# A change to a kernel

A Trainium2 kernel in raw Bass. Each change is traced through the code before it is run; then its result is given, and at the end why.

## The inputs

From the reference program:

~~~python
D_MODEL = 1024
BATCH = 1
SEQ = 256
DEPTH = 2
SSM_GROUPS = 32
SSM_GROUP_CH = 16
SSM_WIDTH = SSM_GROUPS * SSM_GROUP_CH
SSM_STATE = 64
DT_MIN = 0.001
DT_MAX = 0.1
N_HEADS = 8
HEAD_DIM = 64
ATTN_WIDTH = N_HEADS * HEAD_DIM
MOBA_BLOCK = 256
MOBA_TOPK = 3
Q_BLOCK = 128
ROPE_THETA = 10000.0
D_IN = SSM_WIDTH + 3 * ATTN_WIDTH + 2 * D_MODEL
N_GROUPS = 4
EXPERTS_PER_GROUP = 8
N_EXPERTS = N_GROUPS * EXPERTS_PER_GROUP
EXPERT_TOPK = 2
D_EXPERT = 512
EXPERT_ROWS = 256
NORM_EPS = 1e-6
kernel_name = "hybrid_s5_moba_hmoe_trunk"
~~~

The reference program's inputs, by name, type and shape:

~~~text
x: float32 [1, 256, 1024]
norm1_g: float32 [2, 1024]
w_in: float32 [2, 1024, 4096]
ssm_a_re: float32 [2, 32, 64]
ssm_a_im: float32 [2, 32, 64]
ssm_log_dt: float32 [2, 32]
ssm_b_re: float32 [2, 32, 64, 16]
ssm_b_im: float32 [2, 32, 64, 16]
ssm_c_re: float32 [2, 32, 16, 64]
ssm_c_im: float32 [2, 32, 16, 64]
ssm_d: float32 [2, 512]
w_glu: float32 [2, 512, 2048]
q_norm_g: float32 [2, 64]
k_norm_g: float32 [2, 64]
w_attn: float32 [2, 512, 1024]
w_out: float32 [2, 1024, 1024]
norm2_g: float32 [2, 1024]
router_w_group: float32 [2, 1024, 4]
router_b_group: float32 [2, 4]
router_w_expert: float32 [2, 1024, 32]
router_b_expert: float32 [2, 32]
w_gate_up: float32 [2, 32, 1024, 1024]
w_down: float32 [2, 32, 512, 1024]
~~~

## The kernel

This version passes the check below. Parts that the changes do not touch are left out, as marked.

~~~python
import math
from contextlib import ExitStack
import numpy as np
import concourse.bass as bass
from concourse import mybir
F32 = mybir.dt.float32
I32 = mybir.dt.int32
U32 = mybir.dt.uint32
ALU = mybir.AluOpType
ACT = mybir.ActivationFunctionType
AX = mybir.AxisListType
P = 128
DEPTH = 2
D = 1024
SEQ = 256
NT = SEQ // P
KC = D // P
HEADS, HD = 8, 64
GROUPS, GCH, NSTATE = 32, 16, 64
TILES = GROUPS * NSTATE // P
QUADS = TILES // 4
HALF = SEQ // 2
# ... lines 23 to 27 left out
TRIO = 3
# ... lines 29 to 36 left out
FRONT_USES = 7
# ... lines 38 to 40 left out
ROUND15 = 1.5 * 2.0 ** 8
TWO_PI = 6.2831850
LOG2_E = 1.4426950408889634
# ... lines 44 to 49 stand in the diff
for _name, _n in (("ident", P), ("ones", P), ("upto", P), ("causal", P), ("rope_a", NT * HD),
                  ("rope_b", NT * HD), ("slot", SLOTS), ("lane", P), ("expert", EXPERTS), ("egroup", EXPERTS),
                  ("step", TW), ("ov_limit", EXTRA), ("ov_block", OV_BLOCKS),
# ... lines 53 to 58 left out
def constants():
# ... lines 60 to 64 left out
    col = np.arange(P)[None, :]
# ... lines 66 to 93 left out
    def add(self):
        self.n += 1
    def value(self):
        return self.start + self.n
    def next(self):
        self.add()
        return self.value()
    def close(self):
        assert self.n == self.per, (self.n, self.per)
def trunk(nc, x, norm1_g, w_in, ssm_a_re, ssm_a_im, ssm_log_dt, ssm_b_re, ssm_b_im, ssm_c_re, ssm_c_im,
# ... lines 104 to 109 left out
    def signal(name, times=1, start=0):
        sem = ctx.enter_context(nc.semaphore(name))
        per[sem.name], ahead[sem.name] = times, start
        return sem
    def at(sem, rnd, k):
        return rnd * per[sem.name] + k + ahead[sem.name]
    def counted(sem, rnd):
        return Counted(at(sem, rnd, 0), per[sem.name])
    ps = ctx.enter_context(nc.psum_tensor("ps", [P, 8, 512], F32))[:]
    xs = sb("xs", NT * D).rearrange("p (t d) -> p t d", t=NT)
    hT_all = sb("hT", KC * SEQ)
    hT = hT_all.rearrange("p (k s) -> p k s", k=KC)
# ... lines 122 to 138 left out
    carry = sb("carry", 4 * TILES).rearrange("p (r i) -> p r i", r=4)
    gain2 = sb("gain2", KC)
    ssq, std, rstd, rstd_half = (sb(n, NT) for n in ("ssq", "std", "rstd", "rstd_half"))
# ... lines 142 to 163 left out
    def const(name):
        a, b = CONST[name]
        return cst[:, a:b]
# ... lines 167 to 172 left out
    def wide_slot(i):
        return slot_cols(i).rearrange("p (k n) -> p k n", n=D)
# ... lines 175 to 180 left out
    a_ = region(4 * SLOT)
# ... lines 182 to 186 left out
    a_ = region(4 * SLOT)
    pre = a_(2048).rearrange("p (v i t) -> p v i t", v=4, i=4)
    post = a_(2048).rearrange("p (v i t) -> p v i t", v=4, i=4)
    wst = a_(1024).rearrange("p (v i t) -> p v i t", v=2, i=4)
    y1, y2, y3 = a_(128), a_(128), a_(128)
# ... lines 192 to 197 left out
    vtok = vtok_cols.rearrange("p (t n) -> p t n", t=NT)
# ... lines 199 to 205 left out
    a_ = region(7 * SLOT)
    uT = a_(1024).rearrange("p (q s) -> p q s", q=QUADS)
# ... lines 208 to 214 left out
    oT = hT[:, 0:4]
    a_ = region(9 * SLOT)
    b_lhs_cols = a_(2048)
# ... lines 218 to 223 stand in the diff
    c_raw = b_lhs_cols[:, 512:1024].rearrange("p (r q s) -> p r q s", r=2, q=QUADS)
    a_ = region(10 * SLOT)
    xT = a_(1024).rearrange("p (k s) -> p k s", k=KC)
# ... lines 227 to 236 left out
    a_ = region(8 * SLOT)
# ... lines 238 to 248 left out
    front_used = signal("front_used", FRONT_USES)
# ... lines 250 to 256 left out
    u_mm, uT_ready, k_mm = (signal(n) for n in ("u_mm", "uT_ready", "k_mm"))
    q_raw, k_raw, v_raw = (signal(n, 2) for n in ("q_raw", "k_raw", "v_raw"))
# ... lines 259 to 261 left out
    qk_turned, qT_ready, kT_ready = signal("qk_turned", 2), signal("qT_ready", 2), signal("kT_ready", 2)
    scored, maxed, exped = signal("scored", 3), signal("maxed", 3), signal("exped", 16)
# ... lines 264 to 269 stand in the diff
    ya_mm, mixed = signal("ya_mm", 3), signal("mixed", 4)
    mixT_mm, mixT_act, mixT_dve = signal("mixT_mm", 4), signal("mixT_act", 2), signal("mixT_dve", 2)
    wo_done, x_mid, x_sum, x_new = signal("wo_done", 3), signal("x_mid", 4), signal("x_sum", 4), signal("x_new", 4)
    vec_mm, vec_ready = signal("vec_mm"), signal("vec_ready")
# ... lines 274 to 276 left out
    bt_mm, ct_mm, b_ready, c_ready = signal("bt_mm"), signal("ct_mm"), signal("b_ready", 4), signal("c_ready", 3)
    logits_mm, group_max, group_exp, top_diff, top_exp = (signal(n, k) for n, k in (
        ("logits_mm", 1), ("group_max", 1), ("group_exp", 2), ("top_diff", 1), ("top_exp", 1)))
    assigned, pos_mm, spared, routed, ov_listed = (signal(n) for n in ("assigned", "pos_mm", "spared", "routed", "ov_listed"))
# ... lines 281 to 287 stand in the diff
            s[n] = signal(prefix + n, gathers)
        for n in ("gathered", "xT"):
            s[n] = signal(prefix + n, 2 * gathers)
        for n in ("back", "tanh", "silu", "h", "ffT_mm", "backT_mm", "ffT", "backT", "y0_mm", "y0", "y1"):
# ... lines 292 to 299 stand in the diff
        return ap.unsqueeze(axis).to_broadcast([P] + list(shape))
    win_d = w_in.rearrange("l (k p) n -> l p k n", p=P)
# ... lines 302 to 306 left out
    U0, V0, GS, GA = 0, D, 2 * D, 3 * D
# ... lines 308 to 315 left out
    def _(sp):
        sp.dma_start(xs, x.rearrange("o (t p) d -> p (o t) d", p=P)).then_inc(x_in, 16)
        sp.dma_start(cst, consts).then_inc(const_in, 16)
        for l in range(DEPTH):
            one_layer = bass.ds(l, 1)
            def load_rows(i, w, k, c):
                sp.dma_start(wide_slot(i), flat(w[one_layer, :, k:k + 4, c:c + D])).then_inc(landed[i], 16)
# ... lines 323 to 327 left out
            def load_expert(i, index):
                sp.dma_start(wide_slot(i), expert_part(index, i)).then_inc(landed[i], 16)
# ... lines 330 to 384 left out
            with sp.If(most > 0):
# ... lines 386 to 389 left out
                with sp.Fori(0, OV_PAIRS) as i:
                    sp.wait_ge(ov_used, at(ov_used, l, i * 3))
                    for e in range(2):
                        expert = sp.value_load(ov_ids[0:1, bass.ds(i * 2 + e, 1)], min_val=0, max_val=EXPERTS - 1)
                        for part in range(3):
                            slot = TRIO * part + e
                            sp.dma_start(wide_slot(slot), expert_part(l * EXPERTS + expert, slot)).then_inc(ov_landed, 16)
                sp.wait_ge(ov_used, at(ov_used, l, 3 * OV_PAIRS))
                sp.sem_inc(settled, 1)
            with sp.Else():
                sp.sem_inc(ov_landed, per[ov_landed.name])
            sp.nop()
            with sp.Fori(1, UNITS - 1) as u:
                for part in range(3):
                    sp.wait_ge(unit_used, at(unit_used, l, u * 3 + (part - 2)))
                    sp.sem_inc(settled, 1)
                    for e in range(TRIO):
                        load_expert(TRIO * part + e, l * EXPERTS + u * TRIO + e)
            for part in range(3):
                sp.wait_ge(unit_used, at(unit_used, l, 3 * (UNITS - 2) + part + 1))
                sp.sem_inc(settled, 1)
                for e in range(2):
                    load_expert(TRIO * part + e, l * EXPERTS + TRIO * (UNITS - 1) + e)
        for half in range(2):
# ... lines 414 to 418 left out
    def _(pe):
        def norm(n):
            for k in range(KC):
                if n and k % 4 == 0:
                    pe.wait_ge(x_new, at(x_new, n - 1, 2 * (k // 4 + 1)))
                if n and k == 0:
                    pe.wait_ge(vec_ready, at(vec_ready, n, 1))
                for t in range(NT):
                    mm = pe.transpose(ps[:, k // 2, (k % 2) * SEQ + t * P:(k % 2) * SEQ + (t + 1) * P],
                                      xs[:, t, k * P:(k + 1) * P], const("ident"))
                if k % 2:
                    mm.then_inc(hT_mm, 1)
        def setup_vectors(n):
            pe.wait_ge(rows_in, at(rows_in, n, per[rows_in.name]))
# ... lines 433 to 439 stand in the diff
            for r in range(2):
                for q in range(QUADS):
# ... lines 442 to 447 stand in the diff
                for q in range(QUADS):
                    mm = pe.transpose(ps[:, 2 + r, q * P:(q + 1) * P],
                                      c_exp[:, r, q].rearrange("p g s -> p (g s)"), const("ident"))
            mm.then_inc(ct_mm, 1)
        pe.sem_inc(unit_used, ahead[unit_used.name])
        pe.sem_inc(ov_used, ahead[ov_used.name])
# ... lines 454 to 457 left out
        for l in range(DEPTH):
            def weights(i, turn):
                pe.wait_ge(landed[i], at(landed[i], l, 16 * (turn + 1)))
            def project_u():
                for k in range(KC):
                    pe.wait_ge(hT_ready, at(hT_ready, l, k + 1))
                    if k % 4 == 0:
                        weights(k // 4, 0)
                    for c in range(4):
                        mm = pe.matmul(ps[:, 4 + c // 2, (c % 2) * SEQ:(c % 2 + 1) * SEQ],
                                       wide_slot(k // 4)[:, k % 4, c * P:(c + 1) * P], hT[:, k],
                                       start=(k == 0 and c % 2 == 0), stop=(k == KC - 1), skip_group_check=True)
                mm.then_inc(u_mm, 1)
            def spread_rms():
                pe.wait_ge(diag_ready, at(diag_ready, l, 2))
# ... lines 473 to 485 stand in the diff
                    for t in range(NT):
# ... lines 487 to 492 stand in the diff
                    pe.wait_ge(uT_ready, at(uT_ready, l, 1))
                if k == 0:
                    pe.wait_ge(b_ready, at(b_ready, l, 4))
                if k == 1:
                    pe.wait_ge(v_raw, at(v_raw, l, 2))
                if k >= 2:
                    pe.wait_ge(scanned, at(scanned, l, k - 1))
                for part in range(2):
                    for j in (0, 2, 1, 3):
                        r = slice(64 * (j // 2), 64 * (j // 2) + 64)
                        mm = pe.matmul(ps[:, 4 + 2 * (k % 2) + j // 2, (2 * part + j % 2) * P:(2 * part + j % 2 + 1) * P],
                                       b_lhs[r, part, j % 2, q], uT[r, q, half * HALF:(half + 1) * HALF],
                                       start=True, stop=True)
                mm.then_inc(bu_done, 1)
            def scan_output(k):
                q = k % 4
                if k == 0:
                    pe.wait_ge(c_ready, at(c_ready, l, 3))
                if k >= 2:
                    pe.wait_ge(y_ready, at(y_ready, l, k - 1))
                pe.wait_ge(rotated, at(rotated, l, 4 * (k + 1)))
                for v in range(4):
                    for j in range(4):
                        mm = pe.matmul(ps[32 * j:32 * j + 32, Y_BANK[k], 0:P],
                                       c_lhs[:, (0, 1, 2, 2)[v], q, 32 * j:32 * j + 32], post[:, v, j],
                                       start=(v == 0), stop=(v == 3), skip_group_check=True)
                mm.then_inc(y_done, 1)
# ... lines 520 to 526 stand in the diff
                for t in range(NT):
                    for c in range(4):
                        mm = pe.transpose(ps[:, c // 2, (c % 2) * SEQ + t * P:(c % 2) * SEQ + (t + 1) * P],
                                          raw[:, 2 * w + t, c * P:(c + 1) * P], const("ident"))
                mm.then_inc(qk_turned, 1)
            BATCH = [(0, range(0, 8)), (1, range(0, 4)), (1, range(4, 8))]
            def bank(b):
                return (0, 2, 0)[b]
            def scores(b):
                tile, heads = BATCH[b]
                n = P * (tile + 1)
                if b == 0:
                    pe.wait_ge(qT_ready, at(qT_ready, l, 2))
# ... lines 540 to 545 stand in the diff
                    r = slice(64 * (h % 2), 64 * (h % 2) + 64)
                    mm = pe.matmul(ps[:, bank(b) + h % 2, (i // 2) * n:(i // 2 + 1) * n],
                                   qT[r, h // 2, tile * P:(tile + 1) * P], kT[r, h // 2, 0:n], start=True, stop=True)
                mm.then_inc(scored, 1)
            def turn_probs(b):
                pe.wait_ge(exped, at(exped, l, (8, 12, 16)[b]))
                for j in range(8):
                    mm = pe.transpose(ps[:, bank(b) + j // 4, (j % 4) * P:(j % 4 + 1) * P], probs[:, j * P:(j + 1) * P],
                                      const("ident"))
                mm.then_inc(p_turned, 1)
            def values(b):
                tile, heads = BATCH[b]
                pe.wait_ge(pT_ready, at(pT_ready, l, 2 * (b + 1)))
                for i, h in enumerate(heads):
                    s = (h % 2) * (len(heads) // 2) + i // 2
                    for c in range(tile + 1):
                        j = s * (tile + 1) + c
                        mm = pe.matmul(ps[:, bank(b), i * HD:(i + 1) * HD], probs[:, j * P:(j + 1) * P],
                                       vtok[:, c, h * HD:(h + 1) * HD], start=(c == 0), stop=(c == tile))
                mm.then_inc(pv_done, 1)
            def turn_attention():
                pe.wait_ge(o_ready, at(o_ready, l, 3))
                for t in range(NT):
                    for c in range(4):
# ... lines 570 to 593 stand in the diff
                    pe.wait_ge(oT_ready, at(oT_ready, l, 2))
                    weights(2, 2)
                if u >= 2:
                    pe.wait_ge(mixed, at(mixed, l, u - 1))
                for c in range(4):
# ... lines 599 to 621 stand in the diff
                    pe.wait_ge(mixT_act, at(mixT_act, l, t))
                    pe.wait_ge(mixT_dve, at(mixT_dve, l, t))
                for c in range(KC):
                    mm = pe.transpose(ps[:, 2 + c // 4, (c % 4) * P:(c % 4 + 1) * P], mix[:, t, c * P:(c + 1) * P],
                                      const("ident"))
                    if c % 4 == 3:
                        mm.then_inc(mixT_mm, 1)
            def project_out(t, half, ks=range(KC)):
                if half == 0 and 0 in ks:
                    pe.wait_ge(mixT_act, at(mixT_act, l, t + 1))
                    pe.wait_ge(mixT_dve, at(mixT_dve, l, t + 1))
                    pe.wait_ge(glu_out, at(glu_out, l, 3 + t))
# ... lines 634 to 638 left out
                if KC - 1 in ks:
                    mm.then_inc(front_used if t and half else wo_done, 1)
            def turn_x(t, half):
                pe.wait_ge(x_mid, at(x_mid, l, 2 * t + half + 1))
                for c in range(4 * half, 4 * half + 4):
                    bank = 7 if t and c >= 6 else 2 * t + half
                    mm = pe.transpose(ps[:, bank, (c % 4) * P:(c % 4 + 1) * P], xs[:, t, c * P:(c + 1) * P], const("ident"))
                mm.then_inc(x_turned, 1)
            def route(t, half):
# ... lines 648 to 653 left out
                for k in range(4 * half, 4 * half + 4):
                    mm = pe.matmul(ps[:, 6, t * 36:(t + 1) * 36], hT[:, k, t * P:(t + 1) * P], router_w[:, k],
                                   start=(k == 0), stop=(k == KC - 1))
                if t == NT - 1 and half:
# ... lines 658 to 697 stand in the diff
            turn_mix(1)
            project_out(0, 1, range(4, KC))
# ... lines 700 to 713 left out
            pe.matmul(ps[:, 7, 64:96], const("ones"), assign[:, 1], start=False, stop=True, skip_group_check=True).then_inc(pos_mm, 1)
# ... lines 715 to 732 left out
            def scatter(S, i, first=False, last=False):
                pe.wait_ge(S["backT"], at(S["backT"], l, i + 1))
                for half in range(2):
                    pe.wait_ge(S[("y0", "y1")[half]], at(S[("y0", "y1")[half]], l, i + 1))
# ... lines 737 to 741 left out
            def unit(i, experts, lane_cols, first=False, last=False):
                for h in range(2):
                    pe.wait_ge(main["xT"], at(main["xT"], l, 2 * i + (h + 1)))
                    for e in range(experts):
                        slot = TRIO * h + e
# ... lines 747 to 761 left out
                for e in range(experts):
                    slot = 2 * TRIO + e
# ... lines 764 to 829 left out
    def _(act):
# ... lines 831 to 840 left out
        def norm_squares(n):
            for t in range(NT):
                act.activation(junk[:, t], xs[:, t], ACT.Square, accum_out=ssq[:, t:t + 1]).then_inc(ssq_act, 1)
            act.wait_ge(ssq_act, at(ssq_act, n, 2))
            act.wait_ge(const_in, 16)
            act.activation(std, ssq, ACT.Sqrt, bias=const("eps"), scale=1.0 / D).then_inc(std_ready, 1)
        def setup_one(n):
            act.wait_ge(turn_ready, at(turn_ready, n, 1))
            act.activation(one[:, 1], one[:, 0], ACT.Sin, scale=TWO_PI).then_inc(one_ready, 1)
            act.activation(one[:, 2], one[:, 0], ACT.Sin, scale=TWO_PI / 2).then_inc(one_ready, 1)
        def setup_sines(n, h):
            act.wait_ge(turns_ready, at(turns_ready, n, h + 1))
            act.activation(turn_b[:, h], turn_a[:, h], ACT.Sin, scale=TWO_PI / 2).then_inc(half_sine, 1)
            act.wait_ge(half_sine, at(half_sine, n, h + 1))
            act.activation(turn_b[:, h], turn_b[:, h], ACT.Square).then_inc(half_ready, 1)
            act.activation(sinT[:, 8 * h:8 * h + 8], turn_a[:, h], ACT.Sin, scale=TWO_PI).then_inc(sin_ready, 1)
# ... lines 857 to 859 left out
        for l in range(DEPTH):
            act.dma_start(gain2, norm2_g[bass.ds(l, 1)].rearrange("o (p k) -> (o p) k", k=KC)).then_inc(gain_in, 16)
# ... lines 862 to 864 left out
            def heads_out(w):
                if w == 0:
                    act.wait_ge(rstd_ready, at(rstd_ready, l, 2))
                    act.wait_ge(front_used, at(front_used, l, 1))
                else:
                    act.wait_ge(k_mm, at(k_mm, l, 1))
                for t in range(NT):
                    act.activation(raw[:, 2 * w + t], ps[:, 2 * w + t], ACT.Copy, scale=rstd[:, t:t + 1]).then_inc((q_raw, k_raw)[w], 1)
                if w == 1:
                    act.wait_ge(qk_ss, at(qk_ss, l, 1))
                for t in range(NT):
                    act.activation(squares[:, t], ps[:, 2 * w + t], ACT.Square, scale=rstd[:, t:t + 1]).then_inc(qk_sq, 1)
            def heads_std(w):
# ... lines 878 to 883 stand in the diff
            def exps(b):
                n = (8, 4, 4)[b]
                w = 1024 // n
                act.wait_ge(maxed, at(maxed, l, b + 1))
                for s in range(n):
                    i = 2 * (s % (n // 2)) + s // (n // 2)
                    act.activation(probs[:, s * w:(s + 1) * w], probs[:, s * w:(s + 1) * w], ACT.Exp,
                                   bias=row_max[:, s:s + 1], scale=ATT_SCALE,
                                   accum_out=row_sum[:, i:i + 1]).then_inc(exped, 1)
            def probs_turned(b):
                act.wait_ge(p_turned, at(p_turned, l, b + 1))
                for n in range(2):
                    act.copy(probs[:, n * 512:(n + 1) * 512], ps[:, (0, 2, 0)[b] + n]).then_inc(pT_ready, 1)
            def gate_tanh(j):
                if j % 4 < 3:
                    act.wait_ge(gate_mm, at(gate_mm, l, j + 1 - j // 4))
                else:
                    act.wait_ge(front_used, at(front_used, l, 3 + j // 4))
                act.activation((ssm_gate_, att_gate)[j // 4][:, j % 4], ps[:, GATE_BANK[j]], ACT.Tanh,
                               scale=rstd_half[:, j % 4 // 2:j % 4 // 2 + 1]).then_inc(gate_out, 1)
            def glu_sigmoid(u):
                if u < 3:
                    act.wait_ge(glu_mm, at(glu_mm, l, u + 1))
                else:
                    act.wait_ge(front_used, at(front_used, l, 5))
                if u >= 2:
                    act.wait_ge(glu_out, at(glu_out, l, u - 1))
                act.activation(glu_tmp[:, u % 2], ps[:, GLU_BANK[u] + 1], ACT.Tanh, scale=0.25).then_inc(glu_tanh, 1)
            heads_out(0)
# ... lines 913 to 951 stand in the diff
                act.copy(hT[:, 0:4, t * P:(t + 1) * P], ps[:, 2].rearrange("p (c s) -> p c s", c=4)).then_inc(mixT_act, 1)
            def x_square(t, half):
                c = slice(512 * half, 512 * half + 512)
                act.activation(rope_cols, xs[:, t, c], ACT.Square, accum_out=mid_ss[:, t, half:half + 1]).then_inc(mid_sq, 1)
                act.wait_ge(mid_sq, at(mid_sq, l, 2 * t + half + 1))
            def x_out(t, half, n):
                act.wait_ge(x_turned, at(x_turned, l, 2 * t + half + 1))
                act.copy(hT[:, 4 * half:4 * half + n, t * P:(t + 1) * P],
                         ps[:, 2 * t + half, 0:n * P].rearrange("p (c s) -> p c s", c=n)).then_inc(x_act, 1)
            for t in range(NT):
                act.wait_ge(x_mid, at(x_mid, l, 2 * t + 1))
                x_square(t, 0)
                act.activation(ssq[:, t:t + 1], mid_ss[:, t, 0:1], ACT.Identity, bias=const("eps"), scale=1.0 / D).then_inc(mid_bias, 1)
# ... lines 965 to 970 left out
                act.activation(std[:, t:t + 1], mid_ss[:, t, 1:2], ACT.Sqrt, bias=ssq[:, t:t + 1], scale=1.0 / D).then_inc(mid_std, 1)
            act.wait_ge(logits_mm, at(logits_mm, l, 1))
            for t in range(NT):
                act.copy(x_rows[:, t], x_cols[:, t]).then_inc(x_rows_ready, 1)
# ... lines 975 to 982 left out
            def unit(S, i, gate_up_done):
                gate_up_done()
                act.activation(act_buf, ps[:, 0], ACT.Tanh, scale=0.5).then_inc(S["tanh"], 1)
                act.wait_ge(S["ffT_mm"], at(S["ffT_mm"], l, i + 1))
                act.copy(ffT.rearrange("p c s -> p (c s)"), ps[:, 0]).then_inc(S["ffT"], 1)
                act.wait_ge(S["y0_mm"], at(S["y0_mm"], l, i + 1))
                act.copy(ybuf[:, 0], ps[:, 2]).then_inc(S["y0"], 1)
# ... lines 990 to 1008 left out
    def _(ve):
# ... lines 1010 to 1022 left out
        def angles(S, h):
            a, b = turn_a[:, h], turn_b[:, h]
            tiles = slice(8 * h, 8 * h + 8)
# ... lines 1026 to 1141 left out
        for l in range(DEPTH):
# ... lines 1143 to 1152 left out
            ve.tensor_tensor(uT, ps[:, 4:6].rearrange("p b (q s) -> p (b q) s", q=2), wide(rms_inv, 1, [QUADS, SEQ]),
                             ALU.mult).then_inc(uT_ready, 1)
# ... lines 1155 to 1166 left out
            def scan(k):
                half, q = divmod(k, 4)
                tiles = slice(4 * q, 4 * q + 4)
                b = 4 + 2 * (k % 2)
                ve.wait_ge(bu_done, at(bu_done, l, k + 1))
                cs, sn = (x[:, tiles, 0:HALF].rearrange("p (b j) t -> p b j t", b=2) for x in (cosT, sinT))
                re, im = (ps[:, b:b + 2, r * SEQ:(r + 1) * SEQ].rearrange("p b (j t) -> p b j t", j=2) for r in range(2))
                out4 = [pre[:, v].rearrange("p (b j) t -> p b j t", b=2) for v in range(4)]
                if k > 0:
                    ve.wait_ge(scanned, at(scanned, l, k))
                for o, x, table in ((0, re, cs), (1, im, sn), (2, im, cs), (3, re, sn)):
                    ve.tensor_tensor(out4[o], x, table, ALU.mult).then_inc(dve_layer, 1)
# ... lines 1179 to 1181 left out
                ve.wait_ge(dve_layer, L.next() - 1)
                ve.tensor_tensor(pre[:, 2], pre[:, 2], pre[:, 3], ALU.subtract).then_inc(dve_layer, 1)
# ... lines 1184 to 1191 stand in the diff
                        ins = ve.tensor_tensor_scan(wst[:, r, j], decay[:, 4 * q + j:4 * q + j + 1].to_broadcast([P, HALF]),
                                                    pre[:, 2 * r, j], first, ALU.mult, ALU.add)
                ins.then_inc(scanned, 1)
            def skip(k):
                half, q = divmod(k, 4)
                ve.wait_ge(y_done, at(y_done, l, k + 1))
                if k > 0:
                    ve.wait_ge(z_ready, at(z_ready, l, k))
                ve.scalar_tensor_tensor(y1, uT[:, q, half * HALF:(half + 1) * HALF], turned("skip")[:, q:q + 1],
                                        ps[:, Y_BANK[k], 0:P], ALU.mult, ALU.add).then_inc(y_ready, 1)
            def softmax_in(b):
# ... lines 1203 to 1205 left out
                bank = (0, 2, 0)[b]
                flat_ps = ps[:, bank:bank + 2].rearrange("p b n -> p (b n)")
                if b == 0:
                    v, w = (z.rearrange("p (s k) -> p s k", s=8) for z in (probs, flat_ps))
                    ve.tensor_tensor(v, w, wide(const("causal"), 1, [8, P]), ALU.add).then_inc(dve_layer, 1)
# ... lines 1211 to 1214 left out
                else:
# ... lines 1216 to 1218 left out
                    ve.tensor_tensor(v[:, :, 1], w[:, :, 1], wide(const("causal"), 1, [4, P]), ALU.add).then_inc(dve_layer, 1)
# ... lines 1220 to 1224 left out
            def attention_out(b):
# ... lines 1226 to 1230 left out
                ve.tensor_tensor(dst, ps[:, (0, 2, 0)[b], 0:n * HD].rearrange("p (h d) -> p h d", h=n),
                                 wide(row_inv[:, 0:n], 2, [n, HD]), ALU.mult).then_inc(o_ready, 1)
# ... lines 1233 to 1249 left out
            def glu_gate(u):
                ve.wait_ge(glu_tanh, at(glu_tanh, l, u + 1))
                ve.scalar_tensor_tensor(glu_tmp[:, u % 2], glu_tmp[:, u % 2], 1.0, ps[:, GLU_BANK[u]], ALU.add,
                                        ALU.mult).then_inc(dve_layer, 1)
                ve.wait_ge(dve_layer, L.next())
                t, half = divmod(u, 2)
                ve.scalar_tensor_tensor(mix[:, t, 512 * half:512 * half + 512], ssm_gate_[:, u], 1.0, glu_tmp[:, u % 2], ALU.add,
                                        ALU.mult).then_inc(glu_out, 1)
            def add_attention(u):
                t, half = divmod(u, 2)
                m = mix[:, t, 512 * half:512 * half + 512]
                if u < 3:
                    ve.wait_ge(ya_mm, at(ya_mm, l, u + 1))
                else:
                    ve.wait_ge(front_used, at(front_used, l, 6))
                ve.scalar_tensor_tensor(att_gate[:, u], att_gate[:, u], 1.0, ps[:, u % 2], ALU.add, ALU.mult).then_inc(dve_layer, 1)
                ve.wait_ge(dve_layer, L.next())
                ve.wait_ge(glu_out, at(glu_out, l, u + 1))
                ve.scalar_tensor_tensor(m, m, 0.25, att_gate[:, u], ALU.mult, ALU.add).then_inc(mixed, 1)
            def mix_turned(t):
                ve.wait_ge(mixT_mm, at(mixT_mm, l, 2 * (t + 1)))
                ve.tensor_copy(hT[:, 4:8, t * P:(t + 1) * P], ps[:, 3].rearrange("p (c s) -> p c s", c=4)).then_inc(mixT_dve, 1)
            def residual(t, half):
                if t and half:
                    ve.wait_ge(front_used, at(front_used, l, 7))
# ... lines 1275 to 1278 left out
            def turned_x(t, half):
                ve.wait_ge(x_turned, at(x_turned, l, 2 * t + half + 1))
                bank, first = (1, 0) if t == 0 else (7, 2)
                ve.tensor_copy(hT[:, 4 + first:8, t * P:(t + 1) * P],
                               ps[:, bank, first * P:4 * P].rearrange("p (c s) -> p c s", s=P)).then_inc(x_dve, 1)
# ... lines 1284 to 1286 left out
            for v, (b, sign) in enumerate(((2, 1.0), (2, -1.0), (3, -1.0))):
                ve.tensor_scalar(c_lhs[:, v].rearrange("p q s -> p (q s)"), ps[:, b], sign, None,
                                 ALU.mult).then_inc(c_ready, 1)
# ... lines 1290 to 1294 left out
            skip(6)
            softmax_in(0)
# ... lines 1297 to 1313 stand in the diff
            residual(0, 1)
            turned_x(0, 1)
# ... lines 1316 to 1319 left out
            ve.reciprocal(rstd, std).then_inc(mid_rstd, 1)
# ... lines 1321 to 1332 left out
            ve.sem_inc(settled, 1)
# ... lines 1334 to 1337 left out
            ve.sem_inc(settled, 1)
# ... lines 1339 to 1345 left out
            for t in range(NT):
                ve.tensor_scalar(emask[:, t], const("egroup"), ids[:, 0, t:t + 1], None, ALU.is_equal).then_inc(dve_layer, 1)
                L.add()
            ve.wait_ge(dve_layer, L.value())
            ve.tensor_scalar(assign, emask, 1.0, BIG, ALU.subtract, ALU.mult).then_inc(dve_layer, 1)
# ... lines 1351 to 1410 left out
                ve.tensor_copy(ybuf[:, 1], ps[:, 3]).then_inc(S["y1"], 1)
# ... lines 1412 to 1502 left out
                ve.tensor_tensor_scan(ov_cum, const("ones")[:, 0:NJ], ov_on, 0.0, ALU.mult, ALU.add).then_inc(dve_list, 1)
# ... lines 1504 to 1581 left out
    def _(pool):
        def setup(n):
# ... lines 1584 to 1592 left out
            for v, (f, r) in enumerate(((f_re, 0), (f_im, 1), (f_re, 1), (f_im, 0))):
                pool.tensor_tensor(b_tmp[:, v], b_raw[:, r], wide(f, 2, [TILES, GCH]), ALU.mult).then_inc(pool_setup, 1)
                pool.wait_ge(pool_setup, S.next())
            pool.tensor_tensor(b_tmp[:, 0], b_tmp[:, 0], b_tmp[:, 1], ALU.subtract).then_inc(pool_setup, 1)
            pool.wait_ge(pool_setup, S.next())
            pool.tensor_tensor(b_tmp[:, 2], b_tmp[:, 2], b_tmp[:, 3], ALU.add).then_inc(pool_setup, 1)
            pool.wait_ge(pool_setup, S.next())
# ... lines 1600 to 1605 left out
        for l in range(DEPTH):
# ... lines 1607 to 1609 left out
            for w in range(2):
                pool.tensor_tensor(rope[:, w, 0], ra, wide(qk_gain[:, w], 1, [NT, HD]), ALU.mult).then_inc(pool_layer, 1)
                pool.wait_ge(pool_layer, L.next())
                for f in range(2):
# ... lines 1614 to 1617 left out
                    else:
                        ins.then_inc(pool_layer, 1)
                        pool.wait_ge(pool_layer, L.next())
            pool.wait_ge(rope_ready, at(rope_ready, l, 1))
            def rotate(k):
                half, q = divmod(k, 4)
                tiles = slice(4 * q, 4 * q + 4)
                pool.wait_ge(scanned, at(scanned, l, k + 1))
                if k > 0:
                    pool.wait_ge(y_done, at(y_done, l, k))
# ... lines 1628 to 1661 stand in the diff
                    pool.wait_ge(qk_inv, at(qk_inv, l, 1))
                r3 = raw[:, t].rearrange("p (h d) -> p h d", h=HEADS)
# ... lines 1664 to 1666 left out
                pool.tensor_tensor(r3, r3, wide(head_ss[:, t], 2, [HEADS, HD]), ALU.mult).then_inc(pool_layer, 1)
                pool.wait_ge(pool_layer, L.next())
                pool.tensor_tensor(t3, r3, wide(rope[:, 0, 0, t], 1, [HEADS, HD]), ALU.mult).then_inc(pool_layer, 1)
                pool.wait_ge(pool_layer, L.next())
                for f in range(2):
                    pool.tensor_tensor(t4[:, :, f], r4[:, :, 1 - f], wide(rope[:, 0, 1, t, 32 * f:32 * f + 32], 1, [HEADS, 32]), ALU.mult).then_inc(pool_layer, 1)
                    pool.wait_ge(pool_layer, L.next())
# ... lines 1674 to 1683 left out
            pool.sem_inc(settled, 1)
            pool.tensor_tensor(router_w, router_w, wide(turned("norm2"), 2, [KC, 36]), ALU.mult).then_inc(router_ready, 1)
# ... lines 1686 to 1708 left out
~~~

## The check

Each version is built for the chip and then run in the instruction-level simulator with its race detector on. The run must end, and the outputs must be finite and agree with the reference within bounds. A version can fail by a data race, a semaphore race, a deadlock, NaN or inf, wrong values, a read of memory that it has not written, or a refusal by the build. The simulator fills memory that was never written with NaN and refuses most reads of bytes that still belong to an earlier tile. The race detector takes semaphore waits and drains, with what follows from them, as order. Queue order serves between TensorE's matmuls and transposes, except in the row-tile case below; on another engine it does not order a compute instruction's write after an earlier compute instruction's read, whatever the distance. It also counts as data races, when nothing orders them, two engines on one PSUM bank and 32-partition quadrant, reads included; two matmuls from different row tiles of one tiling mode into one bank and quadrant; and two Pool instructions in which different Q7 cores both read or both write the same 16 partitions, the cores being counted from each operand's start partition. A wait on an engine's compute instruction covers its earlier compute instructions. Most reads of SBUF or PSUM bytes last written under another tensor's name are refused, padding included.

## Change 1, to the kernel above

~~~diff
--- before.py
+++ after.py
@@ -44,6 +44,7 @@
 LN2_HIGH = 0.693359375
 LN2_LOW = 0.6931471805599453 - LN2_HIGH
 GELU_C = 0.7978845608028654
+GELU_CUBE = 0.044715
 ATT_SCALE = HD ** -0.5
 CONST = {}
 _at = 0
@@ -218,6 +219,7 @@
     c_lhs_cols = a_(1536)
     cosT = a_(TILES * TW).rearrange("p (i t) -> p i t", i=TILES)
     sinT = a_(TILES * TW).rearrange("p (i t) -> p i t", i=TILES)
+    edge = a_(8).rearrange("p (r i) -> p r i", r=2)
     b_lhs = b_lhs_cols.rearrange("p (r o q s) -> p r o q s", r=2, o=2, q=QUADS)
     c_lhs = c_lhs_cols.rearrange("p (v q s) -> p v q s", v=3, q=QUADS)
     b_raw = b_lhs_cols[:, 0:512].rearrange("p (r i h) -> p r i h", r=2, i=TILES)
@@ -264,6 +266,7 @@
     p_turned, pT_ready, pv_done, o_ready = signal("p_turned", 3), signal("pT_ready", 6), signal("pv_done", 3), signal("o_ready", 3)
     o_turned, oT_ready = signal("o_turned"), signal("oT_ready", 2)
     bu_done, scanned, rotated, carried = signal("bu_done", 8), signal("scanned", 8), signal("rotated", 32), signal("carried", 4)
+    saved, y_square = signal("saved", 4), signal("y_square", 8)
     y_done, y_ready, gelu_in, gelu_tanh, z_ready = (signal(n, 8) for n in ("y_done", "y_ready", "gelu_in", "gelu_tanh", "z_ready"))
     gate_mm, gate_out = signal("gate_mm", 6), signal("gate_out", 8)
     glu_mm, glu_tanh, glu_out = signal("glu_mm", 3), signal("glu_tanh", 4), signal("glu_out", 4)
@@ -281,7 +284,7 @@
     x_rows_ready = signal("x_rows_ready", 2)
     dve_start, dve_layer, dve_setup, dve_list = signal("dve_start", 2), signal("dve_layer", 134), signal("dve_setup", 66), signal("dve_list", 25)
     settled = signal("settled")
-    pool_layer, pool_setup = signal("pool_layer", 57), signal("pool_setup", 6)
+    pool_layer, pool_setup = signal("pool_layer", 25), signal("pool_setup", 6)
     def pair_signals(prefix, pairs, gathers):
         s = {}
         for n in ("match", "pick"):
@@ -292,8 +295,8 @@
             s[n] = signal(prefix + n, pairs)
         return s
     main, over = pair_signals("m_", UNITS, UNITS), pair_signals("ov_", OV_PAIRS, OV_PAIRS + 1)
-    Y_BANK = (2, 3, 2, 3, 2, 3, 2, 7)
-    GATE_BANK = (0, 1, 0, 1, 0, 1, 4, 5)
+    Y_BANK = (2, 2, 2, 2, 2, 2, 2, 7)
+    GATE_BANK = (0, 1, 0, 1, 0, 3, 3, 4)
     GLU_BANK = (6, 4, 6, 4)
     WO_BANK = (6, 4)
     def wide(ap, axis, shape):
@@ -433,7 +436,7 @@
             pe.sem_inc(settled, 1)
             pe.transpose(ps[:, 0 if n else 7, 0:N_VEC], rows[0:N_VEC, :],
                          const("ident")[0:N_VEC, 0:N_VEC]).then_inc(vec_mm, 1)
-        def setup_matrices(l):
+        def setup_inputs_matrix(l):
             pe.wait_ge(expanded, at(expanded, l, 4))
             pe.wait_ge(q_raw, at(q_raw, l, 2))
             pe.wait_ge(qk_sq, at(qk_sq, l, 2))
@@ -442,6 +445,7 @@
                     mm = pe.transpose(ps[:, r, q * P:(q + 1) * P],
                                       b_exp[:, r, 4 * q:4 * q + 4].rearrange("p i g h -> p (i g h)"), const("ident"))
             mm.then_inc(bt_mm, 1)
+        def setup_outputs_matrix(l):
             pe.wait_ge(k_raw, at(k_raw, l, 2))
             pe.wait_ge(qk_sq, at(qk_sq, l, 4))
             for r in range(2):
@@ -473,13 +477,10 @@
                 for t in range(NT):
                     mm = pe.matmul(ps[:, 6, t * P:(t + 1) * P], const("ones"), diag[:, t], start=True, stop=True)
                 mm.then_inc(spread_mm, 1)
-            def project_qkv(which):
+            def project_qk(which):
                 if which == "q":
                     pe.wait_ge(hT_ready, at(hT_ready, l, KC))
-                if which == "v":
-                    pe.wait_ge(uT_ready, at(uT_ready, l, 1))
-                    pe.wait_ge(vec_ready, at(vec_ready, l, 1))
-                bank, slot, col = {"q": (0, 0, 512), "k": (2, 2, 0), "v": (6, 2, 512)}[which]
+                bank, slot, col = {"q": (0, 0, 512), "k": (2, 2, 0)}[which]
                 for k in range(KC):
                     if which == "k" and k % 4 == 0:
                         weights(slot + k // 4, 0)
@@ -487,6 +488,15 @@
                         mm = pe.matmul(ps[:, bank + t], hT[:, k, t * P:(t + 1) * P],
                                        wide_slot(slot + k // 4)[:, k % 4, col:col + 512], start=(k == 0), stop=(k == KC - 1))
                 mm.then_inc(k_mm if which == "k" else front_used, 1)
+            def project_v(t):
+                if t == 0:
+                    pe.wait_ge(uT_ready, at(uT_ready, l, 1))
+                    pe.wait_ge(vec_ready, at(vec_ready, l, 1))
+                for k in range(KC):
+                    mm = pe.matmul(ps[:, 6 + t], hT[:, k, t * P:(t + 1) * P], wide_slot(2 + k // 4)[:, k % 4, 512:D],
+                                   start=(k == 0), stop=(k == KC - 1))
+                if t == NT - 1:
+                    mm.then_inc(front_used, 1)
             def scan_input(k):
                 half, q = divmod(k, 4)
                 if k == 0:
@@ -520,7 +530,7 @@
             def turn_heads(w):
                 if w == 0:
                     pe.wait_ge(q_roped, at(q_roped, l, 2))
-                    pe.wait_ge(gate_out, at(gate_out, l, 6))
+                    pe.wait_ge(gate_out, at(gate_out, l, 5))
                 else:
                     pe.wait_ge(k_roped, at(k_roped, l, 2))
                     pe.wait_ge(qT_ready, at(qT_ready, l, 2))
@@ -540,6 +550,7 @@
                     pe.wait_ge(kT_ready, at(kT_ready, l, 2))
                 if b == 1:
                     pe.wait_ge(y_ready, at(y_ready, l, 7))
+                    pe.wait_ge(gate_out, at(gate_out, l, 7))
                 if b == 2:
                     pe.wait_ge(o_ready, at(o_ready, l, 1))
                 for i, h in enumerate(heads):
@@ -570,24 +581,30 @@
                         mm = pe.transpose(ps[:, 2 + c // 2, (c % 2) * SEQ + t * P:(c % 2) * SEQ + (t + 1) * P],
                                           attn[:, t, c * P:(c + 1) * P], const("ident"))
                 mm.then_inc(o_turned, 1)
-            def gate(j):
+            def gate(j, ks=range(KC)):
                 of_attention, u = divmod(j, 4)
                 t, half = divmod(u, 2)
                 slot = 2 * of_attention
                 if u == 0:
                     weights(slot, 1)
                     weights(slot + 1, 1)
-                if j < 2:
-                    pe.wait_ge(b_ready, at(b_ready, l, 4))
-                elif j < 6:
-                    pe.wait_ge(gate_out, at(gate_out, l, j - 1))
-                else:
-                    pe.wait_ge(scanned, at(scanned, l, 7))
-                for k in range(KC):
+                if 0 in ks:
+                    if j < 2:
+                        pe.wait_ge(b_ready, at(b_ready, l, 4))
+                    elif j < 5:
+                        pe.wait_ge(gate_out, at(gate_out, l, j - 1))
+                    elif j == 5:
+                        pe.wait_ge(c_ready, at(c_ready, l, 3))
+                    elif j == 6:
+                        pe.wait_ge(gate_out, at(gate_out, l, 6))
+                    else:
+                        pe.wait_ge(scanned, at(scanned, l, 7))
+                for k in ks:
                     mm = pe.matmul(ps[:, GATE_BANK[j]], hT[:, k, t * P:(t + 1) * P],
                                    wide_slot(slot + k // 4)[:, k % 4, 512 * half:512 * half + 512],
                                    start=(k == 0), stop=(k == KC - 1))
-                mm.then_inc(front_used if u == 3 else gate_mm, 1)
+                if KC - 1 in ks:
+                    mm.then_inc(front_used if u == 3 else gate_mm, 1)
             def attention_project(u):
                 t, half = divmod(u, 2)
                 if u == 0:
@@ -599,23 +616,25 @@
                     mm = pe.matmul(ps[:, u % 2], oT[:, c, t * P:(t + 1) * P],
                                    wide_slot(2)[:, c, 512 * half:512 * half + 512], start=(c == 0), stop=(c == 3))
                 mm.then_inc(front_used if u == 3 else ya_mm, 1)
-            def ssm_project(u):
+            def ssm_project(u, ks=range(4)):
                 t, half = divmod(u, 2)
-                pe.wait_ge(z_ready, at(z_ready, l, 4 * (t + 1)))
-                if u == 0:
-                    pe.wait_ge(y_ready, at(y_ready, l, 8))
-                    weights(0, 2)
-                    weights(1, 2)
-                elif u == 1:
-                    pe.wait_ge(gate_out, at(gate_out, l, 8))
-                else:
-                    pe.wait_ge(glu_out, at(glu_out, l, u - 1))
-                for k in range(4):
+                if 0 in ks:
+                    pe.wait_ge(z_ready, at(z_ready, l, 4 * (t + 1)))
+                    if u == 0:
+                        pe.wait_ge(y_ready, at(y_ready, l, 8))
+                        weights(0, 2)
+                        weights(1, 2)
+                    elif u == 1:
+                        pe.wait_ge(gate_out, at(gate_out, l, 8))
+                    else:
+                        pe.wait_ge(glu_out, at(glu_out, l, u - 1))
+                for k in ks:
                     for w in range(2):
                         mm = pe.matmul(ps[:, GLU_BANK[u] + w], uT[:, k, t * P:(t + 1) * P],
                                        slot_cols(k // 2).rearrange("p (k c n) -> p k c n", k=2, c=2)[:, k % 2, w, 512 * half:512 * half + 512],
                                        start=(k == 0), stop=(k == 3))
-                mm.then_inc(front_used if u == 3 else glu_mm, 1)
+                if 3 in ks:
+                    mm.then_inc(front_used if u == 3 else glu_mm, 1)
             def turn_mix(t):
                 pe.wait_ge(mixed, at(mixed, l, 2 * (t + 1)))
                 if t:
@@ -658,40 +677,47 @@
                     mm.then_inc(logits_mm, 1)
             project_u()
             spread_rms()
-            project_qkv("q")
-            project_qkv("k")
-            project_qkv("v")
-            setup_matrices(l)
+            project_qk("q")
+            project_qk("k")
+            setup_inputs_matrix(l)
+            project_v(0)
+            setup_outputs_matrix(l)
+            project_v(1)
             scan_input(0)
+            gate(0)
             scan_input(1)
-            for k in range(6):
+            scan_output(0)
+            scan_input(2)
+            for k in range(1, 6):
                 gate(k)
                 scan_output(k)
                 scan_input(k + 2)
             turn_heads(0)
+            gate(6, range(0, 4))
+            turn_heads(1)
+            gate(6, range(4, KC))
             scan_output(6)
-            turn_heads(1)
             scores(0)
-            gate(6)
+            gate(7)
+            scan_output(7)
             turn_probs(0)
             scores(1)
-            scan_output(7)
             values(0)
-            gate(7)
+            ssm_project(0)
             turn_probs(1)
             scores(2)
             values(1)
-            ssm_project(0)
+            ssm_project(1)
             turn_probs(2)
+            ssm_project(2, range(0, 2))
             values(2)
-            ssm_project(1)
+            ssm_project(2, range(2, 4))
             turn_attention()
-            ssm_project(2)
+            ssm_project(3)
             attention_project(0)
             attention_project(1)
-            ssm_project(3)
+            attention_project(2)
             turn_mix(0)
-            attention_project(2)
             attention_project(3)
             project_out(0, 0)
             project_out(0, 1, range(0, 4))
@@ -878,6 +904,12 @@
                 act.wait_ge(qk_ss, at(qk_ss, l, w + 1))
                 act.activation(head_rs[:, 2 * w:2 * w + 2], head_ss[:, 2 * w:2 * w + 2], ACT.Sqrt, bias=const("eps"),
                                scale=1.0 / HD).then_inc(qk_std, 1)
+            def save(k):
+                act.wait_ge(scanned, at(scanned, l, k + 1))
+                act.copy(edge, wst[:, :, :, HALF - 1]).then_inc(saved, 1)
+            def square(k):
+                act.wait_ge(y_ready, at(y_ready, l, k + 1))
+                act.activation(y2, y1, ACT.Square, scale=math.sqrt(GELU_CUBE)).then_inc(y_square, 1)
             def gelu(k):
                 act.wait_ge(gelu_in, at(gelu_in, l, k + 1))
                 act.activation(y2, y3, ACT.Tanh, scale=GELU_C).then_inc(gelu_tanh, 1)
@@ -913,39 +945,48 @@
             heads_std(0)
             heads_out(1)
             heads_std(1)
-            act.wait_ge(front_used, at(front_used, l, 2))
-            for t in range(NT):
-                act.activation(vtok[:, t], ps[:, 6 + t], ACT.Copy, scale=rstd[:, t:t + 1]).then_inc(v_raw, 1)
             act.wait_ge(bt_mm, at(bt_mm, l, 1))
             for r in range(2):
                 for o in range(2):
                     act.activation(b_lhs[:, r, o].rearrange("p q s -> p (q s)"), ps[:, r], ACT.Copy,
                                    scale=const("odd_tile")[:, o:o + 1]).then_inc(b_ready, 1)
-            for k in range(6):
-                gate_tanh(k)
+            act.wait_ge(front_used, at(front_used, l, 2))
+            for t in range(NT):
+                act.activation(vtok[:, t], ps[:, 6 + t], ACT.Copy, scale=rstd[:, t:t + 1]).then_inc(v_raw, 1)
+            save(0)
+            gate_tanh(0)
+            for k in range(5):
+                if k < 3:
+                    save(k + 1)
+                square(k)
+                gate_tanh(k + 1)
                 gelu(k)
             act.wait_ge(qk_turned, at(qk_turned, l, 1))
             for n in range(2):
                 act.copy(qT[:, 2 * n:2 * n + 2].rearrange("p c s -> p (c s)"), ps[:, n]).then_inc(qT_ready, 1)
+            square(5)
             act.wait_ge(qk_turned, at(qk_turned, l, 2))
             for n in range(2):
                 act.copy(kT[:, 2 * n:2 * n + 2].rearrange("p c s -> p (c s)"), ps[:, n]).then_inc(kT_ready, 1)
+            gelu(5)
+            gate_tanh(6)
+            square(6)
             exps(0)
             gelu(6)
-            gate_tanh(6)
+            gate_tanh(7)
             probs_turned(0)
+            square(7)
+            gelu(7)
             exps(1)
-            gelu(7)
-            gate_tanh(7)
+            glu_sigmoid(0)
             probs_turned(1)
             exps(2)
-            glu_sigmoid(0)
+            glu_sigmoid(1)
             probs_turned(2)
-            glu_sigmoid(1)
+            glu_sigmoid(2)
             act.wait_ge(o_turned, at(o_turned, l, 1))
             for n in range(2):
                 act.copy(oT[:, 2 * n:2 * n + 2].rearrange("p c s -> p (c s)"), ps[:, 2 + n]).then_inc(oT_ready, 1)
-            glu_sigmoid(2)
             glu_sigmoid(3)
             for t in range(NT):
                 act.wait_ge(mixT_mm, at(mixT_mm, l, 2 * t + 1))
@@ -1184,8 +1225,10 @@
                 ve.wait_ge(dve_layer, L.next())
                 if k > 0:
                     ve.wait_ge(rotated, at(rotated, l, 4 * k))
-                if k > 0:
-                    ve.wait_ge(carried, at(carried, l, min(k, 4)))
+                if 0 < k <= 4:
+                    ve.wait_ge(saved, at(saved, l, k))
+                if half:
+                    ve.wait_ge(carried, at(carried, l, q + 1))
                 for j in range(4):
                     for r in range(2):
                         first = 0.0 if half == 0 else carry[:, r, 4 * q + j:4 * q + j + 1]
@@ -1297,17 +1340,17 @@
             skip(7)
             attention_out(0)
             softmax_in(1)
+            glu_gate(0)
             attention_out(1)
             softmax_in(2)
-            glu_gate(0)
+            glu_gate(1)
             attention_out(2)
-            glu_gate(1)
             glu_gate(2)
+            glu_gate(3)
             add_attention(0)
             add_attention(1)
-            glu_gate(3)
+            add_attention(2)
             mix_turned(0)
-            add_attention(2)
             add_attention(3)
             residual(0, 0)
             mix_turned(1)
@@ -1628,34 +1671,24 @@
                 for v, (table, r) in enumerate(((cosT, 0), (sinT, 1), (sinT, 0), (cosT, 1))):
                     pool.tensor_tensor(post[:, v], wst[:, r], table[:, tiles, 0:HALF], ALU.mult).then_inc(rotated, 1)
                 if half == 0:
-                    last = [wst[:, r, :, HALF - 1] for r in range(2)]
-                    cs, sn = cosT[:, tiles, HALF], sinT[:, tiles, HALF]
-                    c = [carry[:, n, tiles] for n in range(4)]
-                    pool.tensor_tensor(c[0], last[0], cs, ALU.mult).then_inc(pool_layer, 1)
+                    cs, sn = (wide(table[:, tiles, HALF], 1, [2, 4]) for table in (cosT, sinT))
+                    c = carry[:, :, tiles]
+                    pool.wait_ge(saved, at(saved, l, k + 1))
+                    pool.tensor_tensor(c[:, 0:2], edge, cs, ALU.mult).then_inc(pool_layer, 1)
+                    pool.tensor_tensor(c[:, 2:4], edge, sn, ALU.mult).then_inc(pool_layer, 1)
+                    L.add()
                     pool.wait_ge(pool_layer, L.next())
-                    pool.tensor_tensor(c[2], last[1], sn, ALU.mult).then_inc(pool_layer, 1)
+                    pool.tensor_tensor(c[:, 0], c[:, 0], c[:, 3], ALU.subtract).then_inc(pool_layer, 1)
                     pool.wait_ge(pool_layer, L.next())
-                    pool.tensor_tensor(c[1], last[1], cs, ALU.mult).then_inc(pool_layer, 1)
-                    pool.wait_ge(pool_layer, L.next())
-                    pool.tensor_tensor(c[3], last[0], sn, ALU.mult).then_inc(pool_layer, 1)
-                    pool.wait_ge(pool_layer, L.next())
-                    pool.tensor_tensor(c[0], c[0], c[2], ALU.subtract).then_inc(pool_layer, 1)
-                    pool.wait_ge(pool_layer, L.next())
-                    pool.tensor_tensor(c[1], c[1], c[3], ALU.add).then_inc(carried, 1)
+                    pool.tensor_tensor(c[:, 1], c[:, 1], c[:, 2], ALU.add).then_inc(carried, 1)
             def gelu(k):
                 half, q = divmod(k, 4)
-                pool.wait_ge(y_ready, at(y_ready, l, k + 1))
-                pool.tensor_tensor(y2, y1, y1, ALU.mult).then_inc(pool_layer, 1)
-                pool.wait_ge(pool_layer, L.next())
+                pool.wait_ge(y_square, at(y_square, l, k + 1))
                 pool.sem_inc(settled, 1)
-                pool.tensor_scalar(y2, y2, 0.044715, 1.0, ALU.mult, ALU.add).then_inc(pool_layer, 1)
-                pool.wait_ge(pool_layer, L.next())
-                pool.tensor_tensor(y3, y2, y1, ALU.mult).then_inc(gelu_in, 1)
+                pool.scalar_tensor_tensor(y3, y2, 1.0, y1, ALU.add, ALU.mult).then_inc(gelu_in, 1)
                 pool.wait_ge(gelu_tanh, at(gelu_tanh, l, k + 1))
                 pool.sem_inc(settled, 1)
-                pool.tensor_scalar(y2, y2, 1.0, 1.0, ALU.mult, ALU.add).then_inc(pool_layer, 1)
-                pool.wait_ge(pool_layer, L.next())
-                pool.tensor_tensor(uT[:, q, half * HALF:(half + 1) * HALF], y2, y1, ALU.mult).then_inc(z_ready, 1)
+                pool.scalar_tensor_tensor(uT[:, q, half * HALF:(half + 1) * HALF], y2, 1.0, y1, ALU.add, ALU.mult).then_inc(z_ready, 1)
             def rope_q(t):
                 if t == 0:
                     pool.wait_ge(q_raw, at(q_raw, l, 2))
~~~

### Trace

1. Hunks in order.
- `GELU_CUBE` is added. `edge`, 8 columns, follows `sinT`. Semaphores `saved` (4) and `y_square` (8) are added. `pool_layer` goes 57 to 25.
- `Y_BANK` becomes 2 for k = 0..6 and 7 for k = 7. `GATE_BANK` becomes (0,1,0,1,0,3,3,4).
- PE: matrix setup is split in two. `project_v(t)` uses banks 6 and 7. `gate` and `ssm_project` take `ks`. The waits on `gate_out` change and the order of calls changes.
- Act: `save`, `square` and a new order of copies, gates, gelus and exps.
- DVE: `scan` waits on `saved` for 0 < k <= 4, and on `carried` only when `half` is 1. The tail is reordered.
- Pool: the carry reads `edge` in two wide operations. gelu becomes two `scalar_tensor_tensor` instructions.

2. Count of `pool_layer`. The old carry gave 5 increments for each of 4 trips (20) and the old gelu 3 for each of 8 (24). 57 - 44 = 13 remain. The new carry gives 3 x 4 = 12 and the new gelu gives none. 13 + 12 = 25 matches the constant, and `L.add()` with `L.next()` waits for both wide products.

3. Operands of the carry. `wide(table[:, tiles, HALF], 1, [2, 4])` is [P,2,4], as are `edge` and `c[:, 0:2]`. c0 = re·cos, c1 = im·cos, c2 = re·sin, c3 = im·sin. c0 - c3 and c1 + c2 are the old formulas. The last two instructions touch disjoint rows. Values hold.

4. gelu arithmetic. `Square` with scale sqrt(0.044715) gives 0.044715·y1², and (y2 + 1)·y1 is the old `y3`. After tanh, (y2 + 1)·y1 is the old result. `square(k)` writes `y2` after `y_ready` k+1. `skip(k)` itself waited for `z_ready` k, so Pool's earlier read of `y2` is complete. The Trainium skill does not say whether Pool takes `scalar_tensor_tensor`, so a small risk of a build refusal stays.

5. Who writes and reads `edge`? The writer is Act: `act.wait_ge(scanned, at(scanned, l, k + 1))`, then `act.copy(edge, ...)`. The reader is Pool in `rotate(k)`, after `pool.wait_ge(saved, at(saved, l, k + 1))`. Read after write is ordered. The `wst` reuse is ordered too: `scan(1)` waits for `saved` 1 and `rotated` 4.

6. Is write after read on `edge` ordered? There is one copy for four trips.
- Act issues `save(0)`, `gate_tanh(0)`, then for k = 0 `save(1)`, which waits for `scanned` 2. The wait of `gate_tanh(0)` is `gate_mm` 1, from PE's `gate(0)`.
- `scanned` 2 is the end of DVE `scan(1)`. Its printed waits are `bu_done` 2, `scanned` 1, `dve_layer`, `rotated` 4 and `saved` 1. With `half` = 0 it no longer waits for `carried`.
- `rotated` 4 is raised by the fourth `post` product of `rotate(0)`. Pool reads `edge` only afterwards, in the two wide products. A wait on the fourth product covers earlier instructions, not these later ones.
- `bu_done` 2 comes from `scan_input(1)`, which waits for `v_raw` 2. Neither depends on `carried`.
So nothing printed puts `save(1)`'s write after `rotate(0)`'s read of `edge`.

7. Could unseen lines supply it? The DVE call order of `scan` and `skip` is left out. Were `skip(0)` ahead of `scan(1)`, it would add `y_done` 1, whose PE wait is `rotated` 4 again. No `z_ready` wait exists in `skip(0)`. Three lines inside `scan` are unseen, but the wait that did order carry work, `carried` with min(k, 4), is the one removed. For k = 2 and 3, Act's earlier `gelu(k-2)` waits on `gelu_in`; that may cover Pool's earlier carry reads, depending on Pool's unseen call order.

8. PSUM bank 2 under `Y_BANK`. `scan_output(k)` waits for `y_ready` only `if k >= 2`, and then for k - 1. With banks alternating, that released the bank of k - 2. Now `scan_output(1)` writes bank 2, which `skip(0)` reads, with no `y_ready` 1. `scan_output(2)` waits for `y_ready` 1 while `skip(1)` reads bank 2. Does `rotated` 8 help? `rotate(1)` waits for `scanned` 2 and `y_done` 1. Neither implies `skip(0)` finished unless the unseen order puts `skip(0)` before `scan(1)`, or Pool's `gelu(0)` before `rotate(1)`. `gate(1)` waits only for `b_ready`, and `gate(2)` for `gate_out` 1, which is before `square(0)`. This is a second probable race, in which TensorE writes a bank that VectorE reads; the Trainium skill's PSUM page says such a meeting raises an error and is not arbitrated.

9. Gate banks. `gate(5)` writes bank 3 after `c_ready` 3, whose third copy read bank 3. `gate(6)` reuses it after `gate_out` 6. `gate(7)` writes bank 4 after `scanned` 7, when `scan(6)` has read banks 4 and 5. `turn_heads(0)` takes banks 0 and 1 after `gate_out` 5, the last gate there. `scores(1)` enters banks 2 and 3 after `y_ready` 7 and `gate_out` 7. These are closed.

10. GLU banks. `ssm_project(0)` takes 6 and 7 after `y_ready` 8. `ssm_project(1)` takes 4 and 5 after `gate_out` 8. Later ones wait for `glu_out` u - 1, which follows both the tanh and the DVE gate. Split `ks` ranges keep start at k = 0 and stop at k = 3.

11. Deadlock question. Act now runs `gelu(5)` after the wait for `qk_turned` 2, which needs `k_roped` 2. If the unseen lines make the second key rope wait for Pool's `gelu(5)`, Pool waits for `gelu_tanh` 6 and the ring closes. The deciding order is left out, so this stays open.

12. Weighing. The `edge` write after read is unordered on the printed lines and is met in the first layer at the second scan step, whatever the timing. The bank 2 reuse points the same way at nearly the same place. A deadlock would be met later, and a Pool build refusal is only possible. The forecast is a data race, first on `edge` or on bank 2.

Verdict before the run: it fails with a data race (chance of passing: 10 in 100).

### Result

The version was refused by the build.

~~~text
ValueError: I-5979: Engine Pool is invalid for TensorScalarPtr instruction. Must be DVE. A scalar_tensor_tensor runs only on the Vector engine (DVE), and the compiler refuses the program. Use nc.vector.scalar_tensor_tensor
  line 1739, in kernel: trunk(nc, *args)
  line 1624, in trunk: @block.gpsimd
  line 1714, in _: gelu(k - 1)
  line 1688, in gelu: pool.scalar_tensor_tensor(y3, y2, 1.0, y1, ALU.add, ALU.mult).then_inc(gelu_in, 1)
~~~

## Trying a fix

Step 4 named the refusal that I-5979 confirms: Pool cannot run `scalar_tensor_tensor`. Both gelu instructions need a legal pair, adding two counts on eight trips: 25 + 16 = 41. Steps 6 and 8 name two unordered reuses behind it, `edge` and bank 2, which need `carried` k and `y_ready` k.

~~~diff
--- before.py
+++ after.py
@@ -285,5 +285,5 @@
     dve_start, dve_layer, dve_setup, dve_list = signal("dve_start", 2), signal("dve_layer", 134), signal("dve_setup", 66), signal("dve_list", 25)
     settled = signal("settled")
-    pool_layer, pool_setup = signal("pool_layer", 25), signal("pool_setup", 6)
+    pool_layer, pool_setup = signal("pool_layer", 41), signal("pool_setup", 6)
     def pair_signals(prefix, pairs, gathers):
         s = {}
@@ -519,6 +519,6 @@
                 if k == 0:
                     pe.wait_ge(c_ready, at(c_ready, l, 3))
-                if k >= 2:
-                    pe.wait_ge(y_ready, at(y_ready, l, k - 1))
+                if k > 0:
+                    pe.wait_ge(y_ready, at(y_ready, l, k))
                 pe.wait_ge(rotated, at(rotated, l, 4 * (k + 1)))
                 for v in range(4):
@@ -907,4 +907,5 @@
             def save(k):
                 act.wait_ge(scanned, at(scanned, l, k + 1))
+                act.wait_ge(carried, at(carried, l, k))
                 act.copy(edge, wst[:, :, :, HALF - 1]).then_inc(saved, 1)
             def square(k):
@@ -1686,8 +1687,12 @@
                 pool.wait_ge(y_square, at(y_square, l, k + 1))
                 pool.sem_inc(settled, 1)
-                pool.scalar_tensor_tensor(y3, y2, 1.0, y1, ALU.add, ALU.mult).then_inc(gelu_in, 1)
+                pool.tensor_scalar(y2, y2, 1.0, 1.0, ALU.mult, ALU.add).then_inc(pool_layer, 1)
+                pool.wait_ge(pool_layer, L.next())
+                pool.tensor_tensor(y3, y2, y1, ALU.mult).then_inc(gelu_in, 1)
                 pool.wait_ge(gelu_tanh, at(gelu_tanh, l, k + 1))
                 pool.sem_inc(settled, 1)
-                pool.scalar_tensor_tensor(uT[:, q, half * HALF:(half + 1) * HALF], y2, 1.0, y1, ALU.add, ALU.mult).then_inc(z_ready, 1)
+                pool.tensor_scalar(y2, y2, 1.0, 1.0, ALU.mult, ALU.add).then_inc(pool_layer, 1)
+                pool.wait_ge(pool_layer, L.next())
+                pool.tensor_tensor(uT[:, q, half * HALF:(half + 1) * HALF], y2, y1, ALU.mult).then_inc(z_ready, 1)
             def rope_q(t):
                 if t == 0:
~~~

The replacement pairs use instructions that Pool already ran in the passing kernel, and 41 matches 13 + 12 + 16. `save(k)` now follows the last carry of `rotate(k - 1)`, and `scan_output(k)` follows `skip(k - 1)`. Neither wait closes a ring on the printed lines. What remains is the left-out call order on DVE and Pool, above all for `gelu(5)` against the key ropes, and the room for `edge`. A pass is more likely than not. Chance of passing: 70 in 100.

The patched version passed the check.

The pass confirms that Pool's split gelu builds and that 41 agrees with the code; the patched version was not run on a chip. The refusal is cured, at the price of Pool's fused form. No run tested the `carried` and `y_ready` waits alone. `save(1)` gives up overlap with Pool's previous carry, which separate `edge` columns for each trip would keep. `scan_output(7)` uses bank 7, so its stricter wait orders more than needed.

## Why change 1 failed

The message gives the rule: a `scalar_tensor_tensor` runs only on the Vector engine. The engine and the instruction alone decide, whatever the operands. The build stops at the product into `y3`; the second call, which writes `uT`, breaks the same rule and is never reached. Before the change, Pool's `gelu(k)` used only `tensor_tensor` and `tensor_scalar`, which the build accepted.

On a chip. The build refuses this version, so no program exists and nothing reaches a chip.

The trace in hindsight. Step 4 had the right arithmetic but left engine legality as "a small risk of a build refusal", and step 12 ranked it as "only possible" and forecast a data race instead. Before the change, every printed `scalar_tensor_tensor` stood on `ve`, while Pool's printed arithmetic used only `tensor_tensor` and `tensor_scalar`. A form new to Pool called for more weight, and a build refusal precedes every race.

Steps 6 and 8 named races that no run reported, since the refused version never reached the race detector. The patched version has waits at both places, and its pass does not show that either race would have been reported. Whether bank 2 needed its wait rests on the call order of `scan` and `skip` on DVE and of `rotate` and `gelu` on Pool, which is left out. The ring left open in step 11 does not close in the patched version, which ran to the end.

To carry over. When a change gives an engine an instruction that it did not run before, such as `scalar_tensor_tensor` on Pool, check first that the engine takes that instruction, because a build refusal is met before any race.
